# A change to a kernel

A Trainium2 kernel in raw Bass. Each change is traced through the code before it is run; then its result is given, and at the end why.

## The inputs

From the reference program:

~~~python
D_MODEL = 1024
BATCH = 1
SEQ = 512
DEPTH = 1
HEAD_DIM = 64
H_A = 4
H_B = 4
H_C = 4
KV_C = 2
H_D = 4
N_MIXERS = 4
D_MIX = HEAD_DIM * (H_A + H_B + H_C + H_D)
N_IN = 3 * HEAD_DIM * H_A + 3 * HEAD_DIM * H_B + HEAD_DIM * (H_C + 2 * KV_C) + 3 * HEAD_DIM * H_D + H_D
DILATED_GROUPS = ((128, 1), (512, 4), (2048, 16))
BAND_BLOCK = 128
MOBA_BLOCK = 256
MOBA_TOPK = 3
MOBA_Q_CHUNK = 128
SWA_WINDOW = 128
FOX_Q_BLOCK = 128
N_BUCKETS = 32
T5_MAX_DISTANCE = 2048
N_BIAS_HEADS = H_A + H_B + H_C
D_FF = -(-(8 * D_MODEL) // (3 * 256)) * 256
EPS = 1e-6
NEG = -1e30
SCALE = HEAD_DIM ** -0.5
kernel_name = 'hybrid_parallel_heads_dilated_moba_swa_fox'
_drawn_inputs = setup_inputs
def setup_inputs(seed: int = 0) -> dict:
    key = jax.random.key(seed)
    ks = jax.random.split(key, 13)
    nrm = jax.random.normal
    return {
        'x': nrm(ks[0], (BATCH, SEQ, D_MODEL), jnp.float32),
        'norm1_g': 1.0 + 0.1 * nrm(ks[1], (DEPTH, D_MODEL), jnp.float32),
        'w_in': nrm(ks[2], (DEPTH, D_MODEL, N_IN), jnp.float32) * D_MODEL ** -0.5,
        'f_bias': 2.0 + 0.5 * nrm(ks[3], (DEPTH, H_D), jnp.float32),
        'sinks': 0.5 * nrm(ks[4], (DEPTH, H_C), jnp.float32),
        'mix_norm_g': 1.0 + 0.1 * nrm(ks[5], (DEPTH, D_MIX), jnp.float32),
        'w_out': nrm(ks[6], (DEPTH, D_MIX, D_MODEL), jnp.float32) * D_MIX ** -0.5,
        'norm2_g': 1.0 + 0.1 * nrm(ks[7], (DEPTH, D_MODEL), jnp.float32),
        'w_gate': nrm(ks[8], (DEPTH, D_MODEL, D_FF), jnp.float32) * D_MODEL ** -0.5,
        'w_up': nrm(ks[9], (DEPTH, D_MODEL, D_FF), jnp.float32) * D_MODEL ** -0.5,
        'w_down': nrm(ks[10], (DEPTH, D_FF, D_MODEL), jnp.float32) * D_FF ** -0.5,
        'rel_bias': 0.5 * nrm(ks[11], (N_BUCKETS, N_BIAS_HEADS), jnp.float32),
        'final_g': 1.0 + 0.1 * nrm(ks[12], (D_MODEL,), jnp.float32),
    }
def setup_inputs(seed=0):
    import zlib
    import numpy as np
    out = dict(_drawn_inputs(seed))
    spreads = {}
    factors = {'sinks': 8.0}
    for name, (base, spread) in spreads.items():
        noise = np.random.default_rng([zlib.crc32(name.encode()), seed]).standard_normal(out[name].shape)
        drawn = base * np.exp(spread * noise) if base else spread * noise
        out[name] = __import__('jax').numpy.asarray(drawn.astype(out[name].dtype))
    for name, factor in factors.items():
        out[name] = (out[name] * factor).astype(out[name].dtype)
    return out
~~~

## The kernel

This version passes the check below. Parts that the changes do not touch are left out, as marked.

~~~python
from contextlib import ExitStack
import numpy as np
import concourse.bass as bass
from concourse import mybir
F32 = mybir.dt.float32
F32R = mybir.dt.float32r
ALU = mybir.AluOpType
ACT = mybir.ActivationFunctionType
P = 128
SEQ = 512
D_MODEL = 1024
HEAD_DIM = 64
N_BUCKETS = 32
T5_MAX_DISTANCE = 2048
D_FF = 2816
EPS = 1e-6
NEG = -1e30
SCALE = HEAD_DIM ** -0.5
LOWEST = -3.0e38
NT = SEQ // P
NK = D_MODEL // P
FC = D_FF // P
PAIRS = 8
STEPS = 8 * PAIRS
GROUP_D, GROUP_A, GROUP_B, GROUP_C = range(4)
RAW = 4
SPLIT = 4
UNIT = NK * P
MIX_SLOTS = 6
MIX_AT = [768, 0, 256, 512]
Q_AT = [2048, 0, 768, 1536]
K_AT = [2304, 256, 1024, 1792]
V_AT = [2560, 512, 1280, 1920]
F_AT = 2816
# ... lines 35 to 40 stand in the diff
    return pair // 2
def head_of(pair, side):
    c = pair % 2
    return c + 2 * side if group_of(pair) == GROUP_C else 2 * c + side
def keys_of(n):
    pair, side, i = n // 8, n // 4 % 2, n % 4
    first = P * (i - 1) if group_of(pair) == GROUP_C and i else 0
    return pair, side, i, first, P * (i + 1) - first
def kv_slot(pair):
# ... lines 50 to 67 stand in the diff
        return u
    def ahead(u):
        events.append(("split", u + SPLIT - 1))
        events.append(("load", u + SPLIT - 1 + RAW))
    def projection(kind, pair):
# ... lines 73 to 98 stand in the diff
            unit_job[u] = j
            events.append(("out", group, half, t, u, j))
            if t == 1:
                ahead(u)
            yield
            events.append(("drain_out", group, half, t, j))
    def chain(*parts):
        for part in parts:
            yield from part
# ... lines 108 to 143 stand in the diff
        if 0 <= s - 1 < STEPS:
            events.append(("norm", s - 1))
# ... lines 146 to 166 stand in the diff
    n = np.maximum(dist, 0)
    exact = N_BUCKETS // 2
# ... lines 169 to 174 left out
    add = np.zeros((BIAS_HEADS + 1, ROW), np.float32)
# ... lines 176 to 178 left out
    add[MASK_ROW] = np.where(causal, 0.0, NEG)
    pick = np.zeros((P, 4, P), np.float32)
    for h in range(4):
        pick[h::32, h] = 1.0
    return onehot, add, pick
def hybrid_layer(nc, x, units, gains, mix_gain, f_bias, sinks, rel_bias, onehot, band_add, pick, out):
    EVENTS, UNIT_JOB, JOBS, U_MLP = plan()
# ... lines 186 to 205 stand in the diff
        job_of[what, 7] = job_of[what, 6]
    bias_rows = nc.dram_tensor("bias_rows", (BIAS_HEADS, ROW), F32, kind="Internal")
    def skewed(rows, row, step):
        return bass.AP(tensor=rows, offset=row * ROW, ap=[[1, P], [step * ROW, 2], [1, SEQ]])
    with ExitStack() as ctx:
        def sb(name, shape, dt=F32, stack=ctx):
            return stack.enter_context(nc.sbuf_tensor(name, shape, dt))
        def sem(name):
            return ctx.enter_context(nc.semaphore(name))
        xs = sb("xs", [P, NT, D_MODEL])
        h_hi = sb("h_hi", [P, NK, SEQ], F32R)
        h_lo = sb("h_lo", [P, NK, SEQ], F32R)
        raw = sb("raw", [P, RAW, UNIT])
        w_hi = sb("w_hi", [P, SPLIT, UNIT], F32R)
        w_lo = sb("w_lo", [P, SPLIT, UNIT], F32R)
        gain = sb("gain", [P, D_MODEL])
        ident = sb("ident", [P, P])
        mirror = sb("mirror", [P, P])
        ones = sb("ones", [P, P])
# ... lines 225 to 228 left out
        minus_half = sb("minus_half", [P, NT])
        zero_row = sb("zero_row", [4, SEQ])
# ... lines 231 to 236 stand in the diff
        shift = sb("shift", [P, STEPS])
        total = sb("total", [P, STEPS])
# ... lines 239 to 241 left out
        tb = sb("tb", [P, 2, 1024])
# ... lines 243 to 255 left out
        pick_f = sb("pick_f", [P, 4, P], F32, attn)
        s_buf = sb("s_buf", [P, 3, SEQ], F32, attn)
        sq = sb("sq", [P, 2, SEQ], F32, attn)
        vt = sb("vt", [P, 2, SEQ], F32, attn)
        attn.close()
        mlp = ctx.enter_context(ExitStack())
        gu_hi = sb("gu_hi", [P, FC, SEQ], F32R, mlp)
        gu_lo = sb("gu_lo", [P, FC, SEQ], F32R, mlp)
# ... lines 264 to 266 left out
        ps = ctx.enter_context(nc.psum_tensor("ps", [P, 8, SEQ], F32))
        PROJ, SCORE, TURN, VALUE = 0, 2, 4, 6
        x_landed = [sem(f"x_landed{t}") for t in range(NT)]
        gain_landed = sem("gain_landed")
        const_landed = sem("const_landed")
        table_landed = sem("table_landed")
# ... lines 273 to 275 left out
        out_stored = sem("out_stored")
        consts_ready = sem("consts_ready")
        squared = sem("squared")
# ... lines 279 to 284 stand in the diff
        split_hi = sem("split_hi")
        split_lo = sem("split_lo")
# ... lines 287 to 289 left out
        top_ready = sem("top_ready")
# ... lines 291 to 298 left out
        kept_lo = sem("kept_lo")
        values_ready = sem("values_ready")
# ... lines 301 to 306 stand in the diff
        gu_lo_ready = sem("gu_lo_ready")
        down_done = sem("down_done")
        added = sem("added")
        def as_f32(ap):
            return ap.bitcast(F32)
# ... lines 312 to 324 left out
        def by_tiles(ap):
            return ap.rearrange("p (t c) -> p t c", c=P)
        def every_row(which):
            return bass.AP(tensor=gains.tensor, offset=which * D_MODEL, ap=[[0, P], [1, D_MODEL]])
        block = ctx.enter_context(nc.Block())
        @block.sync
        def _(sp):
# ... lines 332 to 335 left out
            for e in EVENTS:
                if e[0] == "load":
                    u = e[1]
# ... lines 339 to 346 stand in the diff
                    sp.wait_ge(split_lo, it * 4 + (u - RAW + 1))
                    sp.dma_start(raw[:, u % RAW, :], units[it * 4 + u]).then_inc(raw_landed[u % RAW], 16)
            sp.wait_ge(scaled, 2 * NT)
            sp.dma_start(gain[:], every_row(2)).then_inc(gain_landed, 16)
# ... lines 351 to 360 stand in the diff
            pool.dma_start(rows, band_add[0:BIAS_HEADS, :]).then_inc(table_landed, 16)
            pool.dma_start(table[:], rel_bias).then_inc(table_landed, 16)
# ... lines 363 to 369 stand in the diff
                               pattern=[[-1, P]], channel_multiplier=1).then_inc(consts_ready, 1)
            pool.memset(mirror[:], 0.0).then_inc(consts_ready, 1)
            pool.wait_ge(consts_ready, 3)
            pool.affine_select(out=mirror[:], in_=mirror[:], compare_op=ALU.not_equal, fill=1.0, base=1 - P,
                               pattern=[[1, P]], channel_multiplier=1).then_inc(consts_ready, 1)
            pool.memset(minus_half[:], -0.5).then_inc(consts_ready, 1)
            pool.memset(ones[:], 1.0).then_inc(consts_ready, 1)
            pool.memset(as_f32(decay[:]), 0.0).then_inc(consts_ready, 1)
# ... lines 378 to 383 stand in the diff
                    pool.wait_ge(squared, NT * which + t + 1)
                    pool.tensor_scalar(mean[:, which, t:t + 1], ssq[:, which, t:t + 1], 1.0 / D_MODEL, EPS,
                                       ALU.mult, ALU.add).then_inc(mean_ready, 1)
# ... lines 387 to 390 left out
                elif e[0] == "store_rows":
                    pool.wait_ge(bank_drained, 2)
                    pool.dma_start(bias_rows.ap(), rows).then_inc(rows_stored, 16)
                elif e[0] == "bias":
# ... lines 395 to 401 stand in the diff
                        src = bass.AP(tensor=band_add.tensor, offset=MASK_ROW * ROW,
                                      ap=[[1, P], [0, 2], [1, SEQ]])
# ... lines 404 to 408 left out
                elif e[0] == "norm":
# ... lines 410 to 414 left out
                    pool.tensor_scalar(probs, probs, inv[:, n:n + 1], 1.0, ALU.mult, ALU.mult).then_inc(probs_ready, 1)
                elif e[0] == "values" and e[1] in (10, 11):
                    h = e[1]
# ... lines 418 to 432 stand in the diff
        def _(act):
            def split(u):
                landed(act, u)
# ... lines 436 to 443 stand in the diff
                elif e[0] == "square":
                    _, which, t = e
                    if which == 0:
# ... lines 447 to 458 stand in the diff
                    if pair >= 2:
                        act.wait_ge(scores_ready, 8 * (pair - 1))
                    dst = q_hi[:, pair % 2, :] if kind == "q" else k_hi[:, kv_slot(pair), :]
                    act.activation(by_tiles(dst), projected(kind, j), ACT.Copy,
                                   scale=SCALE if kind == "q" else 1.0).then_inc(job_hi, 1)
# ... lines 464 to 494 left out
                elif e[0] == "gather":
# ... lines 496 to 498 left out
                    if pair >= MIX_SLOTS:
                        act.wait_ge(job_done, job_of["out", group_of(pair - MIX_SLOTS), 1, NT - 1] + 1)
                    head_out = ps[r:r + HEAD_DIM, VALUE + h % 2, :]
# ... lines 502 to 508 stand in the diff
                    for part in range(2):
                        u = U_MLP + 2 * b + part + SPLIT - 1
                        act.wait_ge(raw_landed[u % RAW], it * 16 + 16 * (u // RAW + 1))
# ... lines 512 to 517 left out
                    act.wait_ge(bank_drained, it * 2 + (JOBS + b + 1))
                    act.activation(gu_hi[:, it * 2 + b, :], gated[:, b, :], ACT.Copy).then_inc(gu_hi_ready, 1)
            for u in range(U_DOWN + SPLIT - 1, N_UNITS):
# ... lines 521 to 540 stand in the diff
                ins.then_inc(decay_step, 1)
                dve.wait_ge(decay_step, decay_steps[0])
            for e in EVENTS:
                if e[0] == "split":
                    split(e[1])
# ... lines 546 to 559 stand in the diff
                    dve.wait_ge(table_landed, 48)
                    dve.wait_ge(job_done, j + 1)
                    dve.tensor_tensor(rows[:, at:at + width], ps[0:BIAS_HEADS, PROJ + j % 2, 0:width],
                                      rows[:, at:at + width], ALU.add).then_inc(bank_drained, 1)
                elif e[0] == "drain" and e[1] in "qk":
                    _, kind, pair, j = e
# ... lines 566 to 632 left out
                elif e[0] == "gather":
                    h = e[1]
                    pair, r = h // 2, HEAD_DIM * (h % 2)
                    dve.wait_ge(gathered_hi, 2 * (h + 1))
                    dve.scalar_tensor_tensor(mix_lo[r:r + HEAD_DIM, pair % MIX_SLOTS, :],
# ... lines 638 to 648 stand in the diff
                    dve.wait_ge(job_done, j + 1)
                    dve.wait_ge(g_rstd_ready, g + 1)
                    dve.wait_ge(bank_drained, j)
                    dve.scalar_tensor_tensor(xs[:, t, cols], ps[:, PROJ + j % 2, :], g_rstd[:, g, t:t + 1],
                                             xs[:, t, cols], ALU.mult, ALU.add).then_inc(bank_drained, 1)
            with dve.Fori(0, FC // 2) as it:
                for b in range(2):
# ... lines 656 to 662 left out
                    dve.tensor_tensor(gated[:, b, :], ps[:, SCORE + b, :], act_g[:, b, :],
                                      ALU.mult).then_inc(bank_drained, 1)
                    dve.wait_ge(gu_hi_ready, it * 2 + (b + 1))
                    dve.tensor_tensor(gu_lo[:, it * 2 + b, :], gated[:, b, :], as_f32(gu_hi[:, it * 2 + b, :]),
# ... lines 667 to 687 stand in the diff
            for e in EVENTS:
                if e[0] == "table":
                    _, part, j = e
                    at, width = (0, SEQ) if part == 0 else (SEQ, ROW - SEQ)
                    pe.wait_ge(table_landed, 48)
# ... lines 693 to 718 stand in the diff
                    bank_free(j)
                    pe.wait_ge(bank_drained, job_of["v", pair] + 1)
                    for t in range(NT):
                        ts = slice(t * P, (t + 1) * P)
                        mm = pe.transpose(ps[:, PROJ + j % 2, ts], vt[:, pair % 2, ts], ident[:])
# ... lines 724 to 750 left out
                elif e[0] == "values":
                    h = e[1]
                    pair, slot = h // 2, kv_slot(h // 2)
                    banded = group_of(pair) == GROUP_C
                    pe.wait_ge(kept_lo, 4 * (h + 1))
                    if h % 2 == 0:
# ... lines 757 to 762 stand in the diff
                        q0, q1 = (min(k, 2), NT if k == 0 or not banded else min(k + 2, NT))
                        moving = slice(PT_STRIDE * k + P * q0, PT_STRIDE * k + P * q1)
                        mm = thrice(ps[:, VALUE + h % 2, P * q0:P * q1], (v_hi[:, slot, k, :], v_lo[:, slot, k, :]),
# ... lines 766 to 779 stand in the diff
                    if t == 0:
                        pe.wait_ge(split_lo, u + 1)
                        pe.wait_ge(gathered_lo, 4 * (g + 1))
                    ts = slice(t * P, (t + 1) * P)
                    for c in range(2):
                        slot, cols = (2 * g + c) % MIX_SLOTS, slice(c * SEQ, (c + 1) * SEQ)
# ... lines 786 to 820 stand in the diff
        return w.reshape(NK, P, P).transpose(1, 0, 2).reshape(P, UNIT)
    def heads(pair):
        return [head_of(pair, side) for side in range(2)]
    def columns(start, picked):
# ... lines 825 to 831 stand in the diff
            rows = []
            for pair in (2 * g, 2 * g + 1):
                at = [MIX_AT[g] + h * HEAD_DIM for h in heads(pair)]
# ... lines 835 to 839 left out
        kind = units[u][0]
# ... lines 841 to 843 left out
        pair = seen[kind]
# ... lines 845 to 862 left out
    onehot, band_add, pick = band_constants()
# ... lines 864 to 884 left out
~~~

## The check

Each version is built for the chip and then run in the instruction-level simulator with its race detector on. The run must end, and the outputs must be finite and agree with the reference within bounds. A version can fail by a data race, a semaphore race, a deadlock, NaN or inf, wrong values, a read of memory that it has not written, or a refusal by the build. The simulator fills memory that was never written with NaN and refuses most reads of bytes that still belong to an earlier tile.

## Change 1, to the kernel above

~~~diff
--- before.py
+++ after.py
@@ -35,6 +35,8 @@
 ROW = 640
 BIAS_HEADS = 12
 MASK_ROW = BIAS_HEADS
+PIECES = [10, 10, 10, 10, 15, 14, 12, 8]
+LEAD = 3
 PT_STRIDE = 384
 PT_WIDTH = 3 * PT_STRIDE + SEQ
 def group_of(pair):
@@ -50,18 +52,10 @@
     return pair % 2 if pair < 7 else 0
 def plan():
     events, unit_job, count = [], {}, {"job": 0, "unit": 0}
+    emitted = {"scores": 0, "values": 0}
     def job():
         count["job"] += 1
         return count["job"] - 1
-    def norm(which):
-        for t in range(NT):
-            events.append(("square", which, t))
-            events.append(("root", which, t))
-            events.append(("scale", which, t))
-            for half in range(2):
-                j = job()
-                events.append(("turn_h", which, t, half, j))
-                events.append(("drain_h", which, t, half, j))
     def next_unit():
         u = count["unit"]
         count["unit"] += 1
@@ -73,26 +67,26 @@
         u, j = next_unit(), job()
         unit_job[u] = j
         for r in range(3):
-            events.append(("piece", kind, u, j, r))
+            ks = range((NK * r + 2) // 3, (NK * (r + 1) + 2) // 3)
+            events.append(("piece", kind, u, j, ks, slice(0, SEQ)))
             if r == 1:
                 ahead(u)
+            yield
+        while kind in "qk" and emitted["scores"] < 8 * (pair - 1):
             yield
         events.append(("drain", kind, pair, j))
     def turn_values(pair):
         j = job()
         events.append(("turn_v", pair, j))
         yield
+        while emitted["values"] < 2 * (pair - 1):
+            yield
         events.append(("drain_v", pair, j))
     def projections(pair):
         if pair == 7:
             return projection("q", pair)
         return chain(projection("v", pair), projection("q", pair), turn_values(pair), projection("k", pair))
     def output(group, half):
-        if half == 0:
-            j = job()
-            events.append(("stats", group, j))
-            yield
-            events.append(("drain_stats", group, j))
         u = next_unit()
         for t in range(NT):
             j = job()
@@ -108,36 +102,66 @@
     def run(filler):
         for _ in filler:
             pass
+    def normed(which, *stages):
+        for stage, t in stages:
+            events.append((stage, which, t))
     for u in range(RAW):
         events.append(("load", u))
-    for part in range(2):
-        j = job()
+    tables = [(part, job()) for part in range(2)]
+    f_u, f_j, v_u, v_j = next_unit(), job(), next_unit(), job()
+    unit_job[f_u], unit_job[v_u] = f_j, v_j
+    def half_product(kind, u, j, half):
+        events.append(("piece", kind, u, j, range(NK), slice(half * SEQ // 2, (half + 1) * SEQ // 2)))
+    def split_and_load(u):
+        events.append(("split", u))
+        events.append(("load", u + RAW))
+    normed(0, ("square", 0), ("root", 0), ("square", 1), ("root", 1), ("scale", 0), ("turn_h", 0), ("scale", 1),
+           ("drain_h", 0), ("square", 2), ("root", 2))
+    for part, j in tables:
         events.append(("table", part, j))
+    normed(0, ("turn_h", 1), ("scale", 2))
+    for part, j in tables:
         events.append(("drain_table", part, j))
+    normed(0, ("drain_h", 1))
+    split_and_load(0)
+    normed(0, ("square", 3), ("root", 3), ("turn_h", 2), ("scale", 3), ("drain_h", 2))
+    half_product("f", f_u, f_j, 0)
+    normed(0, ("turn_h", 3), ("drain_h", 3))
     events.append(("store_rows",))
-    for t in range(SPLIT - 1):
-        events.append(("split", t))
-        events.append(("load", t + RAW))
-    norm(0)
+    split_and_load(1)
+    half_product("v", v_u, v_j, 0)
+    half_product("f", f_u, f_j, 1)
+    split_and_load(2)
+    half_product("v", v_u, v_j, 1)
+    events.append(("drain", "f", 0, f_j))
+    ahead(f_u)
+    ahead(v_u)
+    events.append(("drain", "v", 0, v_j))
     events.append(("bias", 0))
     events.append(("bias", 1))
-    run(chain(projection("f", 0), projections(0)))
+    run(chain(projection("q", 0), turn_values(0), projection("k", 0)))
     fillers = [projections(pair + 1) for pair in range(PAIRS - 1)] + [chain()]
-    fillers[2] = chain(fillers[2], output(GROUP_D, 0))
-    fillers[3] = chain(fillers[3], output(GROUP_D, 1))
-    fillers[4] = chain(fillers[4], output(GROUP_A, 0))
-    fillers[6] = chain(fillers[6], output(GROUP_A, 1))
-    fillers[7] = chain(output(GROUP_B, 0))
-    pieces = [10, 10, 15, 14, 15, 10, 7, 5]
+    fillers[4] = chain(fillers[4], output(GROUP_D, 0))
+    fillers[5] = chain(fillers[5], output(GROUP_D, 1))
+    fillers[6] = chain(fillers[6], output(GROUP_A, 0), output(GROUP_A, 1))
+    fillers[7] = chain(output(GROUP_B, 0), output(GROUP_B, 1))
+    def fill(slot):
+        pair, at = slot // 16, slot % 16
+        if pair >= PAIRS:
+            next(fillers[-1], None)
+            return
+        share = PIECES[pair] / 16
+        for _ in range(int(share * (at + 1) + 1e-6) - int(share * at + 1e-6)):
+            next(fillers[pair], None)
+        if at == 15 and pair < PAIRS - 1:
+            run(fillers[pair])
+    for slot in range(LEAD):
+        fill(slot)
     for s in range(STEPS + 5):
-        pair = min(s // 8, PAIRS - 1)
         if s < STEPS:
             events.append(("scores", s))
-        share = pieces[pair] / 8
-        at = s % 8
-        n = int(share * (at + 1) + 1e-6) - int(share * at + 1e-6) if s < STEPS else 1
-        for _ in range(n - n // 2):
-            next(fillers[pair], None)
+            emitted["scores"] += 1
+        fill(2 * s + LEAD)
         if s < STEPS:
             events.append(("max", s))
             events.append(("exp", s))
@@ -146,21 +170,45 @@
         if 0 <= s - 2 < STEPS:
             events.append(("turn", s - 2))
             events.append(("keep", s - 2))
-        for _ in range(n // 2):
-            next(fillers[pair], None)
+        fill(2 * s + 1 + LEAD)
         if s >= 6 and (s - 6) % 4 == 0 and (s - 6) // 4 < 2 * PAIRS:
             events.append(("values", (s - 6) // 4))
+            emitted["values"] += 1
         if s >= 7 and (s - 7) % 4 == 0:
             events.append(("gather", (s - 7) // 4))
-        if s % 8 == 7:
-            run(fillers[pair])
-            if 2 <= pair + 1 < PAIRS:
-                events.append(("bias", pair + 1))
-        if s == STEPS:
-            fillers[-1] = output(GROUP_B, 1)
+        if s % 8 == 2 and 2 <= s // 8 + 1 < PAIRS:
+            events.append(("bias", s // 8 + 1))
+        if s % 16 == 4 and s > 16 and s < STEPS:
+            events.append(("stats", s // 16 - 1))
+        if s == STEPS // 2:
+            events.append(("gain", 1))
     run(fillers[-1])
-    run(chain(output(GROUP_C, 0), output(GROUP_C, 1)))
-    norm(1)
+    events.append(("stats", GROUP_C))
+    c_units = next_unit(), next_unit()
+    def out_tile(t):
+        jobs = job(), job()
+        for half in range(2):
+            unit_job[c_units[half]] = jobs[half]
+            events.append(("out", GROUP_C, half, t, c_units[half], jobs[half]))
+        for half in range(2):
+            events.append(("drain_out", GROUP_C, half, t, jobs[half]))
+    out_tile(0)
+    ahead(c_units[0])
+    normed(1, ("square", 0), ("root", 0))
+    out_tile(1)
+    normed(1, ("scale", 0), ("square", 1), ("root", 1))
+    out_tile(2)
+    normed(1, ("turn_h", 0), ("scale", 1), ("drain_h", 0), ("square", 2), ("root", 2))
+    out_tile(3)
+    normed(1, ("turn_h", 1), ("scale", 2), ("drain_h", 1), ("square", 3), ("root", 3), ("turn_h", 2), ("scale", 3),
+           ("drain_h", 2))
+    events.append(("mlp", 0, 0))
+    normed(1, ("turn_h", 3))
+    normed(1, ("drain_h", 3))
+    ahead(c_units[1])
+    events.append(("mlp", 1, 0))
+    events.append(("mlp", 0, 1))
+    events.append(("mlp", 1, 1))
     return events, unit_job, count["job"], count["unit"]
 def band_constants():
     dist = SEQ - 1 - np.arange(ROW)
@@ -186,20 +234,15 @@
     U_DOWN = U_MLP + 2 * FC
     N_UNITS = U_DOWN + FC
     HEADS = 2 * PAIRS
-    hi_upto, job_of, job_at, hi_count = {}, {}, {}, 0
+    hi_upto, job_of, hi_count = {}, {}, 0
     for e in EVENTS:
-        if e[0] == "drain_h" or e[0] == "drain_v" or (e[0] == "drain" and e[1] in "qk"):
+        if e[0] == "drain_v" or (e[0] == "drain" and e[1] in "qk"):
             hi_count += 1
             hi_upto[e[-1]] = hi_count
         if e[0] == "drain":
             job_of[e[1], e[2]] = e[3]
         if e[0] == "drain_v":
             job_of["v_turned", e[1]] = e[2]
-        if e[0] == "drain_h":
-            job_of["h", e[1]] = e[4]
-            job_at["h", e[1], e[2]] = e[4]
-        if e[0] == "stats":
-            job_of["stats", e[1]] = e[2]
         if e[0] == "out":
             job_of["out", e[1], e[2], e[3]] = e[5]
     for what in ("k", "v", "v_turned"):
@@ -231,6 +274,8 @@
         ssq = sb("ssq", [P, 3, NT])
         mean = sb("mean", [P, 3, NT])
         rstd = sb("rstd", [P, 3, NT])
+        ssq_out = sb("ssq_out", [P, NT, 2])
+        part_mean = sb("part_mean", [P, NT])
         g_mean = sb("g_mean", [P, 4, NT])
         g_rstd = sb("g_rstd", [P, 4, NT])
         top = sb("top", [P, STEPS])
@@ -279,6 +324,9 @@
         mean_ready = sem("mean_ready")
         rstd_ready = sem("rstd_ready")
         scaled = sem("scaled")
+        rows_turned = sem("rows_turned")
+        rows_hi = sem("rows_hi")
+        rows_kept = sem("rows_kept")
         job_done = sem("job_done")
         job_hi = sem("job_hi")
         bank_drained = sem("bank_drained")
@@ -301,6 +349,9 @@
         gathered_hi = sem("gathered_hi")
         gathered_lo = sem("gathered_lo")
         zeros_ready = sem("zeros_ready")
+        squares_added = sem("squares_added")
+        stats_done = sem("stats_done")
+        g_mean_ready = sem("g_mean_ready")
         g_rstd_ready = sem("g_rstd_ready")
         silu_ready = sem("silu_ready")
         gu_hi_ready = sem("gu_hi_ready")
@@ -339,8 +390,9 @@
                     if u >= RAW:
                         sp.wait_ge(split_lo, u - RAW + 1)
                     sp.dma_start(raw[:, u % RAW, :], units[u]).then_inc(raw_landed[u % RAW], 16)
-            sp.wait_ge(scaled, NT)
-            sp.dma_start(gain[:], every_row(1)).then_inc(gain_landed, 16)
+                elif e[0] == "gain":
+                    sp.wait_ge(scaled, NT)
+                    sp.dma_start(gain[:], every_row(1)).then_inc(gain_landed, 16)
             with sp.Fori(0, FC // 2) as it:
                 for b in range(4):
                     u = U_MLP + b + SPLIT - 1 + RAW
@@ -351,10 +403,11 @@
             for u in range(U_DOWN + SPLIT - 1 + RAW, N_UNITS):
                 sp.wait_ge(split_lo, u - RAW + 1)
                 sp.dma_start(raw[:, u % RAW, :], units[u]).then_inc(raw_landed[u % RAW], 16)
-            for t in range(NT):
-                sp.wait_ge(scaled, 2 * NT + t + 1)
-                sp.dma_start(out[t * P:(t + 1) * P, :], xs[:, t, :]).then_inc(out_stored, 16)
-            sp.wait_ge(out_stored, 16 * NT)
+            for m in range(2 * NT):
+                sp.wait_ge(scaled, 2 * NT + m + 1)
+                at = (m // 2, slice(m % 2 * SEQ, (m % 2 + 1) * SEQ))
+                sp.dma_start(out[at[0] * P:(at[0] + 1) * P, at[1]], xs[:, at[0], at[1]]).then_inc(out_stored, 16)
+            sp.wait_ge(out_stored, 16 * 2 * NT)
         @block.gpsimd
         def _(pool):
             pool.dma_start(hot, onehot).then_inc(table_landed, 16)
@@ -363,7 +416,6 @@
             pool.dma_start(fb[:], f_bias).then_inc(const_landed, 16)
             pool.dma_start(sink[:], sinks).then_inc(const_landed, 16)
             pool.dma_start(mix_g[:], mix_gain).then_inc(const_landed, 16)
-            pool.dma_start(pick_f[:], pick).then_inc(const_landed, 16)
             pool.memset(ident[:], 0.0).then_inc(consts_ready, 1)
             pool.wait_ge(consts_ready, 1)
             pool.affine_select(out=ident[:], in_=ident[:], compare_op=ALU.not_equal, fill=1.0, base=0,
@@ -378,6 +430,7 @@
             pool.memset(zero_row[:], 0.0).then_inc(consts_ready, 1)
             for buf in (pt_hi, pt_lo):
                 pool.memset(as_f32(buf[:, :, 3 * PT_STRIDE + 2 * P:3 * PT_STRIDE + 3 * P]), 0.0).then_inc(consts_ready, 1)
+            pool.dma_start(pick_f[:], pick).then_inc(const_landed, 16)
             for e in EVENTS:
                 if e[0] == "root":
                     _, which, t = e
@@ -395,7 +448,7 @@
                     pair = e[1]
                     group, step = group_of(pair), 2 if group_of(pair) == GROUP_C else 1
                     if pair < 2:
-                        pool.wait_ge(job_done, job_of["h", 0] + 1)
+                        pool.wait_ge(rows_turned, 2 * NT)
                     else:
                         pool.wait_ge(top_ready, 8 * (pair - 1))
                     if group == GROUP_D:
@@ -418,15 +471,21 @@
                     pool.wait_ge(values_ready, h + 1)
                     for buf in (pt_hi, pt_lo):
                         pool.memset(as_f32(buf[:, h % 2, 2 * P:4 * P]), 0.0).then_inc(zeros_ready, 1)
-                elif e[0] == "drain_stats":
+                elif e[0] == "stats":
                     g = e[1]
-                    pool.wait_ge(bank_drained, e[2] + 1)
+                    pool.wait_ge(gathered_hi, 8 * (g + 1))
+                    pool.tensor_tensor(sq[:, 0, :], sq[:, 0, :], sq[:, 1, :], ALU.add).then_inc(squares_added, 1)
+                    pool.wait_ge(g_mean_ready, g + 1)
                     pool.tensor_tensor(g_rstd[:, g, :], g_mean[:, g, :], minus_half[:], ALU.pow).then_inc(g_rstd_ready, 1)
             for t in range(NT):
-                pool.wait_ge(squared, 2 * NT + t + 1)
-                pool.tensor_scalar(mean[:, 2, t:t + 1], ssq[:, 2, t:t + 1], 1.0 / D_MODEL, EPS,
+                pool.wait_ge(squared, 2 * NT + 2 * t + 1)
+                pool.tensor_scalar(part_mean[:, t:t + 1], ssq_out[:, t, 0:1], 1.0 / D_MODEL, EPS,
                                    ALU.mult, ALU.add).then_inc(mean_ready, 1)
-                pool.wait_ge(mean_ready, 2 * NT + t + 1)
+                pool.wait_ge(squared, 2 * NT + 2 * t + 2)
+                pool.wait_ge(mean_ready, 2 * NT + 2 * t + 1)
+                pool.tensor_scalar(mean[:, 2, t:t + 1], ssq_out[:, t, 1:2], 1.0 / D_MODEL, part_mean[:, t:t + 1],
+                                   ALU.mult, ALU.add).then_inc(mean_ready, 1)
+                pool.wait_ge(mean_ready, 2 * NT + 2 * t + 2)
                 pool.tensor_tensor(rstd[:, 2, t:t + 1], mean[:, 2, t:t + 1], minus_half[:, 0:1],
                                    ALU.pow).then_inc(rstd_ready, 1)
         @block.scalar
@@ -436,8 +495,6 @@
                 if u >= SPLIT:
                     act.wait_ge(job_done, UNIT_JOB[u - SPLIT] + 1)
                 act.activation(w_hi[:, u % SPLIT, :], raw[:, u % RAW, :], ACT.Copy).then_inc(split_hi, 1)
-            def square(which, t, junk):
-                act.activation(junk, xs[:, t, :], ACT.Square, accum_out=ssq[:, which, t:t + 1]).then_inc(squared, 1)
             for e in EVENTS:
                 if e[0] == "split":
                     split(e[1])
@@ -447,12 +504,19 @@
                         act.wait_ge(x_landed[t], 16)
                     else:
                         act.wait_ge(bank_drained, job_of["out", GROUP_C, 1, t] + 1)
-                    square(which, t, ps[:, VALUE:VALUE + 2, :].rearrange("p a b -> p (a b)"))
+                    if NT * which + t >= 1:
+                        act.wait_ge(squared, NT * which + t)
+                    act.activation(ps[:, VALUE:VALUE + 2, :].rearrange("p a b -> p (a b)"), xs[:, t, :], ACT.Square,
+                                   accum_out=ssq[:, which, t:t + 1]).then_inc(squared, 1)
                 elif e[0] == "drain_h":
-                    _, which, t, half, j = e
-                    act.wait_ge(job_done, j + 1)
-                    act.activation(h_hi[:, 4 * half:4 * half + 4, t * P:(t + 1) * P],
-                                   ps[:, PROJ + j % 2, :].rearrange("p (k c) -> p k c", k=4), ACT.Copy).then_inc(job_hi, 1)
+                    _, which, t = e
+                    for half in range(2):
+                        act.wait_ge(rows_turned, 2 * (NT * which + t) + half + 1)
+                        if which == 1 and t == 0 and half == 0:
+                            act.wait_ge(job_done, job_of["q", PAIRS - 1] + 1)
+                        act.activation(h_hi[:, 4 * half:4 * half + 4, t * P:(t + 1) * P],
+                                       ps[:, TURN + half, :].rearrange("p (k c) -> p k c", k=4),
+                                       ACT.Copy).then_inc(rows_hi, 1)
                 elif e[0] == "drain" and e[1] in "qk":
                     _, kind, pair, j = e
                     act.wait_ge(job_done, j + 1)
@@ -502,7 +566,7 @@
                     act.activation(mix_hi[r:r + HEAD_DIM, pair % MIX_SLOTS, :], head_out, ACT.Copy,
                                    scale=mix_g[r:r + HEAD_DIM, pair:pair + 1]).then_inc(gathered_hi, 1)
                     if h >= 4 and h % 4 == 0:
-                        act.wait_ge(job_done, job_of["stats", h // 4 - 1] + 1)
+                        act.wait_ge(stats_done, h // 4)
                     act.activation(sq[r:r + HEAD_DIM, pair % 2, :], head_out, ACT.Square).then_inc(gathered_hi, 1)
             with act.Fori(0, FC // 2) as it:
                 for b in range(2):
@@ -521,20 +585,17 @@
                 landed(act, u)
                 act.wait_ge(job_done, JOBS + u - SPLIT - U_MLP + 1)
                 act.activation(w_hi[:, u % SPLIT, :], raw[:, u % RAW, :], ACT.Copy).then_inc(split_hi, 1)
-            for t in range(NT):
-                act.wait_ge(added, t + 1)
-                square(2, t, ps[:, 2 * t:2 * t + 2, :].rearrange("p a b -> p (a b)"))
+            for m in range(2 * NT):
+                t, half = m // 2, m % 2
+                act.wait_ge(added, m + 1)
+                act.activation(ps[:, m, :], xs[:, t, half * SEQ:(half + 1) * SEQ], ACT.Square,
+                               accum_out=ssq_out[:, t, half:half + 1]).then_inc(squared, 1)
         @block.vector
         def _(dve):
             def split(u):
                 dve.wait_ge(split_hi, u + 1)
                 dve.tensor_tensor(w_lo[:, u % SPLIT, :], raw[:, u % RAW, :], as_f32(w_hi[:, u % SPLIT, :]),
                                   ALU.subtract).then_inc(split_lo, 1)
-            def scale_rows(which, t, dst):
-                dve.wait_ge(rstd_ready, NT * which + t + 1)
-                dve.wait_ge(gain_landed, 16 * (which + 1))
-                dve.scalar_tensor_tensor(dst, xs[:, t, :], rstd[:, which, t:t + 1], gain[:], ALU.mult,
-                                         ALU.mult).then_inc(scaled, 1)
             decay_steps = [0]
             def step(ins):
                 decay_steps[0] += 1
@@ -546,14 +607,18 @@
                 elif e[0] == "scale":
                     _, which, t = e
                     if t >= 2:
-                        dve.wait_ge(job_done, job_at["h", which, t - 2] + 1)
-                    scale_rows(which, t, tb[:, t % 2, :])
+                        dve.wait_ge(rows_turned, 2 * (NT * which + t - 1))
+                    dve.wait_ge(rstd_ready, NT * which + t + 1)
+                    dve.wait_ge(gain_landed, 16 * (which + 1))
+                    dve.scalar_tensor_tensor(tb[:, t % 2, :], xs[:, t, :], rstd[:, which, t:t + 1], gain[:], ALU.mult,
+                                             ALU.mult).then_inc(scaled, 1)
                 elif e[0] == "drain_h":
-                    _, which, t, half, j = e
-                    dve.wait_ge(job_hi, hi_upto[j])
-                    ks, ts = slice(4 * half, 4 * half + 4), slice(t * P, (t + 1) * P)
-                    dve.tensor_tensor(h_lo[:, ks, ts], ps[:, PROJ + j % 2, :].rearrange("p (k c) -> p k c", k=4),
-                                      as_f32(h_hi[:, ks, ts]), ALU.subtract).then_inc(bank_drained, 1)
+                    _, which, t = e
+                    for half in range(2):
+                        ks, ts = slice(4 * half, 4 * half + 4), slice(t * P, (t + 1) * P)
+                        dve.wait_ge(rows_hi, 2 * (NT * which + t) + half + 1)
+                        dve.tensor_tensor(h_lo[:, ks, ts], ps[:, TURN + half, :].rearrange("p (k c) -> p k c", k=4),
+                                          as_f32(h_hi[:, ks, ts]), ALU.subtract).then_inc(rows_kept, 1)
                 elif e[0] == "drain_table":
                     _, part, j = e
                     at, width = (0, SEQ) if part == 0 else (SEQ, ROW - SEQ)
@@ -638,11 +703,11 @@
                                              ps[r:r + HEAD_DIM, VALUE + h % 2, :], mix_g[r:r + HEAD_DIM, pair:pair + 1],
                                              as_f32(mix_hi[r:r + HEAD_DIM, pair % MIX_SLOTS, :]), ALU.mult,
                                              ALU.subtract).then_inc(gathered_lo, 1)
-                elif e[0] == "drain_stats":
-                    _, g, j = e
-                    dve.wait_ge(job_done, j + 1)
-                    dve.tensor_scalar(g_mean[:, g, :], ps[:, PROJ + j % 2, :].rearrange("p (t c) -> p t c", c=P)[:, :, 0],
-                                      1.0 / (4 * HEAD_DIM), EPS, ALU.mult, ALU.add).then_inc(bank_drained, 1)
+                elif e[0] == "stats":
+                    g = e[1]
+                    dve.wait_ge(stats_done, g + 1)
+                    dve.tensor_scalar(g_mean[:, g, :], by_tiles(ps[:, VALUE + 1, :])[:, :, 0],
+                                      1.0 / (4 * HEAD_DIM), EPS, ALU.mult, ALU.add).then_inc(g_mean_ready, 1)
                 elif e[0] == "drain_out":
                     _, g, half, t, j = e
                     cols = slice(half * SEQ, (half + 1) * SEQ)
@@ -667,21 +732,34 @@
                                       ALU.subtract).then_inc(gu_lo_ready, 1)
             for u in range(U_DOWN + SPLIT - 1, N_UNITS):
                 split(u)
-            def add_down(t):
-                dve.wait_ge(down_done, t + 1)
-                dve.tensor_tensor(xs[:, t, :], ps[:, 2 * t:2 * t + 2, :].rearrange("p a b -> p (a b)"), xs[:, t, :],
-                                  ALU.add).then_inc(added, 1)
+            def add_down(m):
+                at = (slice(None), m // 2, slice(m % 2 * SEQ, (m % 2 + 1) * SEQ))
+                dve.wait_ge(down_done, m + 1)
+                dve.tensor_tensor(xs[at], ps[:, m, :], xs[at], ALU.add).then_inc(added, 1)
+            dve.wait_ge(gain_landed, 16 * 3)
             for t in range(NT + 1):
                 if t < NT:
-                    add_down(t)
-                if t >= 1:
-                    scale_rows(2, t - 1, xs[:, t - 1, :])
+                    add_down(2 * t)
+                for half in range(2):
+                    if t >= 1:
+                        at = (slice(None), t - 1, slice(half * SEQ, (half + 1) * SEQ))
+                        dve.wait_ge(rstd_ready, 2 * NT + t)
+                        dve.scalar_tensor_tensor(xs[at], xs[at], rstd[:, 2, t - 1:t], gain[:, at[2]], ALU.mult,
+                                                 ALU.mult).then_inc(scaled, 1)
+                if t < NT:
+                    add_down(2 * t + 1)
         @block.tensor
         def _(pe):
             def thrice(bank, a, b, first, last):
                 pe.matmul(bank, a[0], b[0], start=first, stop=False)
                 pe.matmul(bank, a[0], b[1], start=False, stop=False)
                 return pe.matmul(bank, a[1], b[0], start=False, stop=last)
+            def gate_or_up(part, b, u, tokens):
+                for k in range(NK):
+                    cols = slice(k * P, (k + 1) * P)
+                    mm = thrice(ps[:, 2 * part + b, tokens], (w_hi[:, u % SPLIT, cols], w_lo[:, u % SPLIT, cols]),
+                                (h_hi[:, k, tokens], h_lo[:, k, tokens]), k == 0, k == NK - 1)
+                return mm
             def bank_free(j):
                 if j >= 2:
                     pe.wait_ge(bank_drained, j - 1)
@@ -693,26 +771,28 @@
                     pe.matmul(ps[0:BIAS_HEADS, PROJ + j % 2, 0:width], table[:], hot[:, at:at + width], start=True,
                               stop=True).then_inc(job_done, 1)
                 elif e[0] == "turn_h":
-                    _, which, t, half, j = e
-                    bank_free(j)
-                    pe.wait_ge(consts_ready, 10)
+                    _, which, t = e
+                    if which == 0:
+                        pe.wait_ge(consts_ready, 2)
                     pe.wait_ge(scaled, NT * which + t + 1)
-                    for k in range(4):
-                        at = (4 * half + k) * P
-                        mm = pe.transpose(ps[:, PROJ + j % 2, k * P:(k + 1) * P], tb[:, t % 2, at:at + P], ident[:])
-                    mm.then_inc(job_done, 1)
+                    for half in range(2):
+                        if NT * which + t >= 1:
+                            pe.wait_ge(rows_kept, 2 * (NT * which + t) + half - 1)
+                        for k in range(4):
+                            at = (4 * half + k) * P
+                            mm = pe.transpose(ps[:, TURN + half, k * P:(k + 1) * P], tb[:, t % 2, at:at + P], ident[:])
+                        mm.then_inc(rows_turned, 1)
                 elif e[0] == "piece":
-                    _, kind, u, j, r = e
-                    if r == 0:
+                    _, kind, u, j, ks, tokens = e
+                    if ks[0] == 0:
                         bank_free(j)
                         pe.wait_ge(split_lo, u + 1)
-                        if u == 0:
-                            pe.wait_ge(bank_drained, job_at["h", 0, NT - 1] + 1)
-                    for k in range((NK * r + 2) // 3, (NK * (r + 1) + 2) // 3):
+                        pe.wait_ge(rows_kept, 2 * tokens.stop // P)
+                    for k in ks:
                         cols = slice(k * P, (k + 1) * P)
-                        mm = thrice(ps[:, PROJ + j % 2, :], (w_hi[:, u % SPLIT, cols], w_lo[:, u % SPLIT, cols]),
-                                    (h_hi[:, k, :], h_lo[:, k, :]), k == 0, k == NK - 1)
-                    if r == 2:
+                        mm = thrice(ps[:, PROJ + j % 2, tokens], (w_hi[:, u % SPLIT, cols], w_lo[:, u % SPLIT, cols]),
+                                    (h_hi[:, k, tokens], h_lo[:, k, tokens]), k == 0, k == NK - 1)
+                    if ks[-1] == NK - 1 and tokens.stop == SEQ:
                         mm.then_inc(job_done, 1)
                 elif e[0] == "turn_v":
                     _, pair, j = e
@@ -757,6 +837,8 @@
                         pe.wait_ge(bank_drained, job_of["v_turned", pair] + 1)
                     if h >= 2:
                         pe.wait_ge(gathered_lo, h - 1)
+                    if h % 4 == 1 and h > 4:
+                        pe.wait_ge(g_mean_ready, h // 4)
                     if banded and h < 14:
                         pe.wait_ge(zeros_ready, 2 * (h - 11))
                     for k in range(NT):
@@ -766,14 +848,13 @@
                                     (pt_hi[:, h % 2, moving], pt_lo[:, h % 2, moving]), k == 0, k == NT - 1)
                     mm.then_inc(values_ready, 1)
                 elif e[0] == "stats":
-                    _, g, j = e
-                    bank_free(j)
-                    pe.wait_ge(gathered_hi, 8 * (g + 1))
+                    g = e[1]
+                    pe.wait_ge(gathered_lo, 4 * (g + 1))
+                    pe.wait_ge(squares_added, g + 1)
                     for t in range(NT):
                         ts = slice(t * P, (t + 1) * P)
-                        for c in range(2):
-                            mm = pe.matmul(ps[:, PROJ + j % 2, ts], sq[:, c, ts], ones[:], start=c == 0, stop=c == 1)
-                    mm.then_inc(job_done, 1)
+                        mm = pe.matmul(ps[:, VALUE + 1, ts], sq[:, 0, ts], ones[:], start=True, stop=True)
+                    mm.then_inc(stats_done, 1)
                 elif e[0] == "out":
                     _, g, half, t, u, j = e
                     bank_free(j)
@@ -786,35 +867,46 @@
                         mm = thrice(ps[:, PROJ + j % 2, :], (mix_hi[:, slot, ts], mix_lo[:, slot, ts]),
                                     (w_hi[:, u % SPLIT, cols], w_lo[:, u % SPLIT, cols]), c == 0, c == 1)
                     mm.then_inc(job_done, 1)
-            pe.wait_ge(bank_drained, JOBS)
-            pe.wait_ge(top_ready, STEPS)
-            with pe.Fori(0, FC // 2) as it:
-                for b in range(2):
+                elif e[0] == "mlp":
+                    _, part, half = e
+                    u, tokens = U_MLP + part, slice(half * SEQ // 2, (half + 1) * SEQ // 2)
+                    pe.wait_ge(split_lo, u + 1)
+                    pe.wait_ge(bank_drained, JOBS)
+                    pe.wait_ge(top_ready, STEPS)
+                    pe.wait_ge(rows_kept, 2 * (NT + tokens.stop // P))
+                    mm = gate_or_up(part, 0, u, tokens)
+                    if half == 1:
+                        mm.then_inc(job_done, 1)
+            def features(it, tiles):
+                for b in tiles:
                     for part in range(2):
                         u = U_MLP + 2 * b + part
                         pe.wait_ge(split_lo, it * 4 + (u + 1))
                         if part == 0:
                             pe.wait_ge(bank_drained, it * 2 + (JOBS + b - 1))
-                        for k in range(NK):
-                            cols = slice(k * P, (k + 1) * P)
-                            mm = thrice(ps[:, 2 * part + b, :], (w_hi[:, u % SPLIT, cols], w_lo[:, u % SPLIT, cols]),
-                                        (h_hi[:, k, :], h_lo[:, k, :]), k == 0, k == NK - 1)
-                        mm.then_inc(job_done, 1)
+                        gate_or_up(part, b, u, slice(0, SEQ)).then_inc(job_done, 1)
+            features(0, [1])
+            with pe.Fori(1, FC // 2) as it:
+                features(it, range(2))
             pe.wait_ge(bank_drained, JOBS + FC)
-            for f in range(FC):
-                u = U_DOWN + f
-                pe.wait_ge(split_lo, u + 1)
+            def down(f, t, half):
+                ts, cols, u = slice(t * P, (t + 1) * P), slice(half * SEQ, (half + 1) * SEQ), U_DOWN + f
+                return thrice(ps[:, 2 * t + half, :], (gu_hi[:, f, ts], gu_lo[:, f, ts]),
+                              (w_hi[:, u % SPLIT, cols], w_lo[:, u % SPLIT, cols]), f == 0, f == FC - 1)
+            def down_ready(f):
+                pe.wait_ge(split_lo, U_DOWN + f + 1)
                 pe.wait_ge(gu_lo_ready, f + 1)
+            for f in range(FC - 2):
+                down_ready(f)
                 for t in range(NT):
-                    ts = slice(t * P, (t + 1) * P)
-                    for half in range(2):
-                        cols = slice(half * SEQ, (half + 1) * SEQ)
-                        mm = thrice(ps[:, 2 * t + half, :], (gu_hi[:, f, ts], gu_lo[:, f, ts]),
-                                    (w_hi[:, u % SPLIT, cols], w_lo[:, u % SPLIT, cols]), f == 0, f == FC - 1)
-                    if f == FC - 1:
-                        mm.then_inc(down_done, 1)
-                if f < FC - 1:
-                    mm.then_inc(job_done, 1)
+                    down(f, t, 0)
+                    mm = down(f, t, 1)
+                mm.then_inc(job_done, 1)
+            down_ready(FC - 2)
+            down_ready(FC - 1)
+            for m in range(2 * NT):
+                down(FC - 2, m // 2, m % 2)
+                down(FC - 1, m // 2, m % 2).then_inc(down_done, 1)
 def weight_units(w_in, w_out, w_gate, w_up, w_down):
     def tiles(w):
         w = np.pad(w, ((0, 0), (0, P - w.shape[1])))
@@ -825,7 +917,7 @@
         return np.concatenate([w_in[:, start + h * HEAD_DIM:start + (h + 1) * HEAD_DIM] for h in picked], axis=1)
     units = {}
     for e in plan()[0]:
-        if e[0] == "piece" and e[4] == 0:
+        if e[0] == "piece":
             units[e[2]] = (e[1],)
         if e[0] == "out" and e[3] == 0:
             _, g, half, _, u, _ = e
~~~

### Trace

1. The hunks, in order.
   - Constants: `PIECES` and `LEAD` are added.
   - `plan()`: `norm` and the stats job are removed. `emitted` guards, half-token pieces, a slot-based filler, new `bias`, `stats`, `gain` and `mlp` events, and a C-output tail mixed with norm 1 are added.
   - Maps: `job_at`, `job_of["h"]` and `job_of["stats"]` go.
   - SBUF: `ssq_out` and `part_mean` are added, 48 bytes per partition.
   - Semaphores: `rows_turned`, `rows_hi`, `rows_kept`, `squares_added`, `stats_done` and `g_mean_ready` are added.
   - SP: the gain load moves, and the output is stored in halves.
   - Pool: `pick_f` moves, stats squares are added there, and the final mean has two parts.
   - ACT and DVE: h drains use TURN banks 4 and 5; stats use bank 7; the final norm works in halves.
   - PE: half-token pieces, `mlp` events, a `Fori` from 1, and the last two down units grouped by bank.

2. Jobs and banks at the start. Tables take jobs 0 and 1, f takes job 2 (bank 0), v takes job 3 (bank 1). `bank_free(2)` waits for `bank_drained` 1 and `bank_free(3)` waits for 2. Both table drains come before `half_product("f", ..., 0)`. The f drain comes before the v drain, so the count follows job order.

3. Half products in one bank. f half 0 writes columns 0:256 with k from 0 to 7, `start` at k==0. f half 1 then does the same on 256:512. Does the second `start` harm the first half? The Trainium skill's PSUM page says `first_mm` clears bits over the whole 2 KiB bank but leaves data. Half 0 has already finished at k==7, so nothing adds to it afterwards. v half 0 sits in bank 1, apart from f. Each group is complete before the other half starts.

4. The wait on half 0. `ks[0] == 0` holds for both halves, so `rows_kept` is awaited at 2*256//128 = 4 and 2*512//128 = 8. `rows_kept` rises by 2 per tile, so 4 means t=0 and 1, the tokens read. `job_done` rises only when `tokens.stop == SEQ`, once per job. For f, half 1 comes after v half 0 on PE, and v half 1 after f half 1, so job order is 2, 3.

5. Splits. `split_and_load(0..2)`, then `ahead(f_u)` gives split 3 and load 7, and `ahead(v_u)` gives split 4 and load 8. Split 4 waits for `UNIT_JOB[0]`, job 2, already issued on PE. The loads 4, 5, 6 follow their splits. No gap appears.

6. h turning. `turn_h` at tile n waits for `rows_kept` 2n+half-1. For n=1, half 0 that is 1 and half 1 is 2, so each bank's preceding drain is done. ACT waits for `rows_turned` 2n+half+1, DVE for `rows_hi` the same. On PE n=1 half 0 needs drain_h 0. In DVE order scale 1 precedes drain_h 0, and scale 2 needs `rows_turned` 2. It sits after drain_h 0. Scale 3 waits for 4, given by turn 1. No cycle. `tb[:, t % 2]` for scale 2 waits for turn 0; for norm 1, scale 0 and 1 rewrite `tb` last read by turns 2 and 3 of norm 0, or by attention bias; `tb` is `[P, 2, 1024]` and is presumably filled by bias. DVE itself handles scores, so its own readings are ordered with waits in lines left out.

7. Constants. `turn_h` needs `ident`: `consts_ready` 2. The Pool sequence is memset ident (1), wait, affine_select (2), memset mirror (3). Can count 2 be met by memset mirror finishing before the affine_select? The Pool memset of mirror follows the select with no wait between. The GPSIMD page says each core starts N+1 as soon as its share of N is done, while completion counts when all eight cores are done. Each core serves N before N+1, so the completion of N+1 on every core implies N done. Count 2 then means the select finished. PE consumption of `ident` alone at 2 closes. Other constants previously covered by the wait of 10 in `turn_h` are `ones`, `mirror`, `minus_half`, `zero_row`, the zero fill of `decay` and the pt zeros. Who now waits for them? `ones` is used by PE stats, after waits on `squares_added`, which Pool increments after its own memsets in Pool order; those were waited on or finished in order. `minus_half` is read by Pool `root`, lines partly omitted. `pick_f` and `mirror` readers are in left-out lines. PE values read `pt_hi` zero columns after `kept_lo`; ordering would come through `probs_ready` from Pool norm, issued after these memsets. The mirror's reader on PE follows `bias` or decay events; its waits are left out.

8. Bias buffer. Pair 0 and 1 biases wait for `rows_turned` 8, all transposes of `tb`. Later biases at s%8==2 for pair s//8+1 wait for `top_ready` 8*(pair-1). At s=10, pair 2 waits for 8; scores of pair 0 are over. At s=10 `max` for 8 and beyond is issued, so it is satisfiable. Scores of pair 2 start at s=16. Pool order: bias waits 8, already produced. For pair 7 at s=50, `tb` slot 1 is free after 48. Norm 1 scale comes after `top_ready` 64 by the DVE stream itself.

9. Emission guards. In `projection`, the q/k drain of pair p waits until scores reach 8(p-1) are emitted. ACT waits for `scores_ready` 8(p-1), issued earlier. `drain_v` waits for values 2(p-1), the heads below pair p-1. `run(fillers[pair])` exhausts it: would the guard spin for ever? `run` at slot 16p+15 equals 2s+1+3, i.e. s=8p+6 (first fill 2s+3 = 16p+15). There scores emitted is 8p+7; the filler is pair p+1 needing 8p. It holds. Values needed: 2p. Values h emitted at s=6+4h; by s=8p+5 the last is h=2p-1 at 8p+2, so 2p emitted. It closes. For p=0, 0 needed. A yield with an open job delays a drain; but the next job in the same generator only follows the drain, so the bank is free.

10. Key lifetime. k slots are `pair % 2` in the shown line, with pair 7 sharing slot 0. k pair p+1 rewrites slot of p-1; guard covers. The drain for kind "q" pair 7 needs 48 scores. `v_turned` slot: values of pair p-1 finish as in step 9.

11. Stats. Event at s=20, 36, 52 for g 0, 1, 2, before the loop's end, and C after. Gather h at s=7+4h: h=3 at s=19, so the stats at s=20 follow gather 3. Values h=4 at s=22 uses bank 6; h=5 at 26 uses bank 7 and waits `g_mean_ready` 1. Stats write `VALUE + 1` bank 7, whose head 3 was read by gather: waits `gathered_lo` 4. ACT square for h=4 waits `stats_done` 1, since `sq` is read by PE. For h 5..7, `sq` follows in order. Pool writes `sq[:, 0, :]` after `gathered_hi` 8. The result is the sum of both pairs, matching the older two-step accumulate. Group 0's `sq` read by Pool at h=4: `stats_done` follows `squares_added`. Good. Then `out` D at fillers[4] starts at slot 64, s about 31; its `gathered_lo` 4 and `g_rstd_ready` 1 are earlier. A in fillers[6]: slot 96, s=47, needs gather 7 at s=35. B in fillers[7], from slot 112, s=55: gather 11 at s=51, stats 52. Fine. mix slots: ACT gather for pair 6 (h=12, s=55) waits for job out D 1 t3, in fillers[5], ended at slot 95. Pair 7 likewise. The stats DVE engine copy of g_mean is before the waiting Pool; Pool blocks on `g_mean_ready`, which needs PE stats, which needs earlier work only.

12. Final C. `stats` C is after gather 15 at s=67. `out_tile` t: two jobs share c_units[0] and [1], t==0 waits `split_lo` u+1. c_units[1] needs to be split already: consumed units ahead lead is SPLIT-1 = 3, so yes. `ahead(c_units[0])` after tile 0 gives split u+3, reusing the slot of unit u-1, last of B, finished. `ahead(c_units[1])` gives split c1+3 = U_MLP+2, reusing the slot of c_units[0], job of the last tile. U_MLP+1 is `c0+3`, good. `mlp` part 0 reads U_MLP (c1+1=c0+2): split by the B ahead. Part 1 reads U_MLP+1, split after tile 0.

13. Bank use. `square` ACT writes `ps[:, 6:8]` junk. In norm 1 square 0, who last used bank 7? Stats C, read by DVE g_mean; ACT waits on `bank_drained` of out C t, and DVE's drain waits for `g_rstd_ready` 4, hence g_mean finished. Bank 6: gather read by DVE earlier, in `gathered_lo`. In norm 0, bank 6 and 7 have no other user. PE `mlp` writes banks 2*part+b: 0 and 2 for b=0. Bank 0 is PROJ; waits `bank_drained` JOBS, all drained, since the C tiles precede. Bank 2 is SCORE, waits `top_ready` 64; are exp readers of bank 2 finished? The ACT exp reads scores perhaps from `s_buf`; the passing code had the same reads guarded by `top_ready`, and by now `gathered_lo` 16 implies every exp is complete.

14. mlp halves. Order: (0,0), then turn_h 3, then (1,0), (0,1), (1,1). (0,0) needs `rows_kept` 2*(4+2)=12, drained by t=1. For (0,1) 16. PE for turn_h 3 comes after (0,0), waits `rows_kept` 14,... from drain 2, which precedes. Job_done increments after (0,1) then (1,1), matching JOBS+1, JOBS+2. `features(0, [1])` waits `bank_drained` JOBS, writes banks 1 and 3. Does h_hi rewriting race the earlier readers? ACT waits job q 7; DVE h_lo follows `rows_hi`. Forget gate f is earlier. Good. TURN banks 4 and 5 in norm 1: PE's first turn_h at n=4 waits `rows_kept` 7 and 8, and `scaled` 5. Prior readers are ACT/DVE `keep` of the last attention turns; the stream has `gathered_lo` 16 awaited by PE in stats C, and `kept_lo` 64 through values. It closes.

15. Does TURN in the beginning collide with `turn` of s or the decay? Pair-0 attention PE turns write banks 4 and 5 after `rows_kept` 8, awaited by f and v half 1. Decay's PE work follows f's drain. Closed.

16. `Fori(1, FC // 2)` on PE: the `it` value runs from 1, so `it * 4 + (u+1)` and `it*2+(JOBS+b-1)` match. ACT and DVE still run from 0. ACT split in the loop waits (left out) on `job_done` it*4 + const, unchanged counts. SP raw waits are unchanged. Loads: last event load is c1+3+4 = U_MLP+6, and the loop begins at U_MLP+7. Matches `U_MLP + b + SPLIT - 1 + RAW`.

17. Down. Units 20 and 21 are both resident (4 slots). Their splits wait `job_done` for units U_DOWN+16 and 17, both below 20. f==0 starts, banks 0..7 separate. The last increments are on `down_done` 1..8. DVE `add_down(m)` reads bank m while PE writes bank m+1: different banks. ACT square writes bank m after `added` m+1. No collision. Splits for units 20, 21 use ACT/DVE before. JOBS + FC drained is awaited.

18. Final norm. Order DVE: add 0, add 1; add 2, scale tile 0 halves, add 3. `squared` 8+2t+1, `mean_ready` 8+2t+1, `rstd_ready` 8+t+1; DVE waits `2 * NT + t` for tile t-1. Scale writes xs half 0 while ACT square reads? rstd depends on both squares. SP stores after `scaled` 8+m+1. `added` counts by DVE in order. `part_mean` column as a Pool pointer scalar, fp32, awaited. The gain load (2) waits `scaled` 8 and landed 48 is awaited once. Gain 1 at s=32 waits `scaled` 4, fine.

19. The accumulators: ACT squares in norm now wait `squared` n before the next, ordering the junk writes. In the final loop each writes its own bank without a wait on `squared`; `ssq_out` columns differ. DVE `drain_out` waits `bank_drained` j: out_tile issues job j0, j1; drains j0 waits `bank_drained` j0, j1 waits j1. `bank_free` for the next tile waits j-1. In fillers, fills may interleave several yields but each job drains in order. `turn_v` waits `bank_drained` v+1, in order. The xs square in norm 1 waits the half 1 drain of t, implying half 0.

20. Weighing. The riskiest accesses are the half-token pieces of f and v, closed by step 3, and the TURN and VALUE banks shared with norm and stats, closed by `gathered_lo`, `g_mean_ready` and `rows_kept`. What remains is left-out lines reading `mirror`, the zeros and `pick_f` after the wait of 10 shrank to 2; no printed line shows a failure. The forecast is that the version should pass.

Verdict before the run: it passes the check (chance of passing: 74 in 100).

### Result

The version passed the check.

## Why change 1 passed

A near version failed with a data race:

~~~text
PsumBankConflict: PSUM bank conflict (core 0): PE WRITE(ps) and the earlier DVE READ(ps) both use PSUM bank 0, partitions 0-31, and nothing orders them: the earlier instruction is DVE instruction #16 and engine PE is only synchronized with DVE instructions through #14.
[cut]
~~~

From that version to this one (the hunks that bear on the fault; 9 others are left out):

~~~diff
--- before.py
+++ after.py
@@ -113,4 +108,5 @@
     for u in range(RAW):
         events.append(("load", u))
+    tables = [(part, job()) for part in range(2)]
     f_u, f_j, v_u, v_j = next_unit(), job(), next_unit(), job()
     unit_job[f_u], unit_job[v_u] = f_j, v_j
@@ -121,9 +117,16 @@
         events.append(("load", u + RAW))
     normed(0, ("square", 0), ("root", 0), ("square", 1), ("root", 1), ("scale", 0), ("turn_h", 0), ("scale", 1),
-           ("drain_h", 0), ("square", 2), ("root", 2), ("turn_h", 1), ("scale", 2), ("drain_h", 1))
+           ("drain_h", 0), ("square", 2), ("root", 2))
+    for part, j in tables:
+        events.append(("table", part, j))
+    normed(0, ("turn_h", 1), ("scale", 2))
+    for part, j in tables:
+        events.append(("drain_table", part, j))
+    normed(0, ("drain_h", 1))
     split_and_load(0)
     normed(0, ("square", 3), ("root", 3), ("turn_h", 2), ("scale", 3), ("drain_h", 2))
     half_product("f", f_u, f_j, 0)
     normed(0, ("turn_h", 3), ("drain_h", 3))
+    events.append(("store_rows",))
     split_and_load(1)
     half_product("v", v_u, v_j, 0)
@@ -134,9 +137,4 @@
     ahead(f_u)
     ahead(v_u)
-    for part in range(2):
-        j = job()
-        events.append(("table", part, j))
-        events.append(("drain_table", part, j))
-    events.append(("store_rows",))
     events.append(("drain", "v", 0, v_j))
     events.append(("bias", 0))
~~~

The easiest place to break is the reuse of banks 0 and 1 by the table products. The `table` branch on PE waits only for `table_landed` and then writes `ps[0:BIAS_HEADS, PROJ + j % 2, 0:width]`. It has no `bank_free(j)`. That is sound only while the tables hold the first two jobs, and `tables = [(part, job()) for part in range(2)]` stands before `f_j` and `v_j`. The f and v products, jobs 2 and 3, do call `bank_free(j)`, so they wait for `bank_drained` 1 and 2, which the two table drains give.

The near version numbered f and v as 0 and 1 and the tables as 2 and 3. Its first table matmul, in bank 0 on 12 rows, followed the half products, and nothing held it for the f drain. The message fits: a PE write in bank 0, partitions 0-31. Counting from 1 the DVE instructions that the near version's events issue (two for each `drain_h`), #14 is the split of unit 1, which v awaits, and #16 is likely the f drain. The rule, that unordered accesses of two engines to one bank and quadrant conflict, is in the message and on the PSUM page. Table 1 could also overwrite v in bank 1 before its drain (not run).

On a chip. No chip run of this version is shown, and a pass in the simulator leaves that open.

The trace in hindsight. The forecast was right. Step 2 decided it, through `bank_free` on jobs 2 and 3, but it did not note that `table` lacks that call. Small errors: step 9, "slot 16p+15 equals 2s+1+3": it is 2s+3, as that step then uses. Step 11, "slot 96, s=47" and "slot 112, s=55": fill slots 2s+4 give 46 and 54, and both still follow gathers 7 and 11. The same step's "starts at slot 64, s about 31" is s=30, and that is where the slots of `fillers[4]` start: its `projections(5)` comes first, so the D output begins later still, after stats D at s=20. Step 14, "waits `rows_kept` 14,...": turn 3 of norm 1 waits for 13 and 14. Steps 6, 7, 13 and 16 leaned on left-out lines for `tb`, `mirror`, `pick_f`, the zeros, bank 2 and the loop splits; the pass settles these for the simulator only.

To carry over. When jobs that share PSUM banks by number are renumbered or moved, check each producer for its own bank wait: one without it is safe only as the first user of its bank, or where an earlier wait on its engine already covers the bank's last reader. Check too that the drains increment the shared count in job order.
